# A change to a kernel

A Trainium2 kernel in Tile. Each change is traced through the code before it is run; then its result is given, and at the end why.

## The inputs

From the reference program:

~~~python
D_MODEL = 1024
BATCH = 1
SEQ = 512
DEPTH = 2
GRID_W = 64
CTX_LEN = 256
N_EVEN = (DEPTH + 1) // 2
N_ODD = DEPTH // 2
N_SUB = 3
N_MOD = 3 * N_SUB
D_FF = ((8 * D_MODEL // 3) + 255) // 256 * 256
FFN_RES = 0.5
LRU_WIDTH = D_MODEL // 2
LRU_BW = 64
LRU_BLOCKS = LRU_WIDTH // LRU_BW
LRU_C = 8.0
CONV_W = 4
WIN_HD = 64
WIN_HEADS = (D_MODEL // 2) // WIN_HD
WIN_KV = WIN_HEADS // 4
WIN_G = WIN_HEADS // WIN_KV
WINDOW = 128
GLB_HD = 128
GLB_HEADS = D_MODEL // GLB_HD
GLB_KV = GLB_HEADS // 4
GLB_G = GLB_HEADS // GLB_KV
Q_BLOCK = 128
ROPE_THETA = 10000.0
EPS = 1e-6
EVEN_SPLITS = (LRU_WIDTH, LRU_WIDTH, WIN_HEADS * WIN_HD, WIN_KV * WIN_HD, WIN_KV * WIN_HD)
ODD_SPLITS = (GLB_HEADS * GLB_HD, GLB_KV * GLB_HD, GLB_KV * GLB_HD)
EVEN_IN = sum(EVEN_SPLITS)
ODD_IN = sum(ODD_SPLITS)
EVEN_OUT = LRU_WIDTH + WIN_HEADS * WIN_HD
ODD_OUT = GLB_HEADS * GLB_HD
kernel_name = 'hybrid_dit_rglru_window_axial_block'
~~~

The reference program's inputs, by name, type and shape:

~~~text
x: float32 [1, 512, 1024]
c: float32 [1, 1024]
ctx: float32 [1, 256, 1024]
c_ctx: float32 [1024]
w_ada: float32 [2, 1024, 9216]
b_ada: float32 [2, 9216]
norm_pre: float32 [2, 3, 1024]
norm_post: float32 [2, 3, 1024]
ffn_w_gate: float32 [2, 2, 1024, 2816]
ffn_w_up: float32 [2, 2, 1024, 2816]
ffn_w_down: float32 [2, 2, 2816, 1024]
even_w_in: float32 [1, 1024, 1792]
even_conv_w: float32 [1, 4, 512]
even_conv_b: float32 [1, 512]
lru_w_a: float32 [1, 2, 8, 64, 64]
lru_b_a: float32 [1, 2, 512]
lru_w_x: float32 [1, 2, 8, 64, 64]
lru_b_x: float32 [1, 2, 512]
lru_lambda: float32 [1, 2, 512]
attn_sink: float32 [1, 8]
even_w_out: float32 [1, 1024, 1024]
odd_w_in: float32 [1, 1024, 1536]
odd_q_norm: float32 [1, 128]
odd_k_norm: float32 [1, 128]
odd_w_out: float32 [1, 1024, 1024]
~~~

## The kernel

This version passes the check below. Parts that the changes do not touch are left out, as marked.

~~~python
import numpy as np
import concourse.bass as bass
import concourse.tile as tile
from concourse import mybir
F32 = mybir.dt.float32
F32R = mybir.dt.float32r
AF = mybir.ActivationFunctionType
ALU = mybir.AluOpType
AX = mybir.AxisListType
P = 128
D = 1024
KD = D // P
T = 512
CTX = 256
DFF = 2816
NF = DFF // P
EPS = 1e-6
CH = 384
class Net:
    STAG = 4
    def __init__(self, tc, a, out, stop=99):
        self.tc, self.nc, self.a, self.out, self.stop = tc, tc.nc, a, out, stop
    def run(self):
        tc = self.tc
        with tc.tile_pool(name="sb", bufs=1) as sb, \
             tc.tile_pool(name="dr", bufs=1, space=bass.MemoryType.DRAM) as self.dp:
            self.cp = self.ws = self.up = self.bp = self.sb = sb
            self.pools, self.bg, self.later, self.rests = [], [], [], []
            self.pps = self.psum_pool("ps")
            self.psum_phase()
            self.consts()
            self.body()
            while self.pools:
                self.pools.pop().__exit__(None, None, None)
    def psum_pool(self, name):
        self.pools.append(self.tc.tile_pool(name=name, bufs=1, space=bass.MemoryType.PSUM, reuse_waits="tile"))
        return self.pools[-1].__enter__()
    def psum_phase(self, all=False):
        while len(self.pools) > (0 if all else 1):
            self.pools.pop().__exit__(None, None, None)
        self.nph = getattr(self, "nph", 0) + 1
        self.accs = 4 if all else 3
        self.pp = self.psum_pool(f"psum{self.nph}")
    def consts(self):
        nc, cp, a = self.nc, self.cp, self.a
        self.ident = cp.tile([P, P], F32, name="ident")
        nc.gpsimd.dma_start(self.ident, a["ident"])
        self.sc = cp.tile([P, KD, 32], F32, name="sc")
        nc.sync.dma_start(self.sc, a["cvec"])
        nc.scalar.activation(self.sc, self.sc, AF.Silu)
        self.mhalf = cp.tile([P, 8], F32, name="mhalf")
        nc.vector.memset(self.mhalf, -0.5)
        self.gpre = cp.tile([P, 6, KD], F32, name="gpre")
        nc.gpsimd.dma_start(self.gpre, a["gpre"])
        self.identr = cp.tile([P, P], F32R, name="identr")
# ... lines 56 to 58 left out
    def c3(self, shape, dt, name):
        return self.sb.tile(shape, dt, tag="c3", bufs=23, name=name)
    def late(self, ins):
        return self.tc.keep_in_program_order(ins)
    def ps(self, name):
        return self.pps.tile([P, 512], F32, tag="ps", bufs=2, name=name)
    def acc(self, name):
        return self.pp.tile([P, 1024], F32, tag="acc", bufs=self.accs, name=name)
    def ada(self, p):
        for _ in self.ada_steps(p):
            pass
    def tick(self, n=1):
        while n and self.bg:
            try:
                next(self.bg[0])
                n -= 1
            except StopIteration:
                self.bg.pop(0)
    def flush(self):
        self.tick(1 << 30)
    def ada_steps(self, p):
        nc, cp = self.nc, self.cp
        acc = self.adatile(f"ada{p}")
        for k in range(KD):
            raws = []
            for b in range(2):
                l, j = divmod(2 * p + b, 9)
                src, name = self.a["w_ada"][l, k * P:(k + 1) * P, j * D:(j + 1) * D], f"wa{p}_{k}{b}"
                if p > 2 or (p == 0 and k > 5):
                    for h in range(2):
                        if p == 0:
                            raws.append(self.c3([P, 512], F32, f"{name}{h}"))
                        else:
                            raws.append(self.ws.tile([P, 512], F32, tag=("whi", "wlo")[h], bufs=8, name=f"{name}{h}"))
# ... lines 93 to 96 left out
                t = self.spare.pop(0) if self.spare else self.ws.tile([P, D], F32, tag="raw", bufs=3, name=name)
# ... lines 98 to 105 left out
        adt = self.bp.tile([P, 2, 512], F32, tag="bu", bufs=2, name=f"adt{p}")
# ... lines 107 to 110 left out
        if any(k != 2 for k in kinds):
# ... lines 112 to 114 left out
            cols = cp.tile([P, 4, 2, 4], F32, name=f"cols{p}")
            nc.vector.tensor_copy(cols, tp.rearrange("p (q g w) -> p g w q", q=4, g=4)[:, :, 0:2, :])
            for b in range(2):
# ... lines 118 to 121 left out
                elif kinds[b] == 1:
                    gs = cp.tile([P, 2, 2, 4], F32, name=f"gs{i}")
# ... lines 124 to 128 left out
        for b in range(2):
# ... lines 130 to 135 left out
            gd = self.dp.tile([2, D], F32, name=f"gd{i}")
# ... lines 137 to 140 left out
    def load_gate(self, i, ctx=True):
        g = []
        for v in range(2 if ctx else 1):
            t = self.bp.tile([P, D], F32, tag=f"G{v}", name=f"G{i}_{v}")
            self.nc.gpsimd.dma_start(t, self.growd[i][v:v + 1, :].to_broadcast([P, D]))
            g.append(t)
        return g
    def raw(self, src, name):
        t = self.ws.tile([P, src.shape[-1]], F32, tag="raw", bufs=3, name=name)
        self.nc.sync.dma_start(t, src)
        return t
    def weights(self, src, name):
        raw = self.raw(src, name)
        n = src.shape[-1]
        return [self.split(raw[:, i:min(i + 512, n)], f"{name}_{i}") for i in range(0, n, 512)]
    def wtile(self, s, n, name):
        return self.ws.tile([P, n], F32R, tag="w" + s, bufs=8, name=name + s)
    def split(self, src, name):
        hi, lo = (self.wtile(s, src.shape[-1], name) for s in ("hi", "lo"))
        self.halves(hi, lo, src)
        return hi, lo
    def halves(self, hi, lo, src, eng=None):
        self.nc.scalar.activation(hi, src, AF.Copy)
        (eng or self.nc.vector).tensor_sub(lo, src, hi.bitcast(F32))
    def mm3(self, out, ah, al, bh, bl, first, last):
        mm = self.nc.tensor.matmul
        mm(out, lhsT=ah, rhs=bh, start=first, stop=False)
        mm(out, lhsT=ah, rhs=bl, start=False, stop=False)
        mm(out, lhsT=al, rhs=bh, start=False, stop=last)
    def rms_r(self, ss, n, name):
        nc = self.nc
        v = self.bp.tile([P, 1], F32, tag="tiny", bufs=12, name=name + "v")
        nc.vector.tensor_scalar(v, ss, 1.0 / n, EPS, op0=ALU.mult, op1=ALU.add)
        r = self.bp.tile([P, 1], F32, tag="tiny", bufs=12, name=name + "r")
        nc.gpsimd.tensor_tensor(r, v, self.mhalf[:, 0:1], op=ALU.pow)
        return r
    def new_u(self, nm, sizes=(CH, CH)):
        return [[self.up.tile([P, KD, n], F32R, tag=f"u{c}{s}", name=f"u{nm}_{c}{s}") for s in "hl"]
                for c, n in enumerate(sizes)]
    def make_u(self, x, z, t, i_shift, u, c, j, sums, name, early=None):
# ... lines 181 to 190 left out
        else:
            ut = bp.tile([P, KD, P], F32, tag="bu", bufs=2, name=name + "ut")
# ... lines 193 to 206 left out
    def junk(self, name):
        return self.bp.tile([P, D], F32, tag="junk", bufs=1, name=name + "q")
    def normed(self, x, z, name):
        nc = self.nc
        ss = self.bp.tile([P, 1], F32, tag="tiny", bufs=12, name=name + "ss")
        nc.scalar.activation(self.junk(name) if x is z else z, x, AF.Square, accum_out=ss)
        r = self.rms_r(ss, D, name)
        nc.gpsimd.tensor_scalar(z, x, r[:, 0:1], 1.0, op0=ALU.mult, op1=ALU.mult)
    def turned(self, tp, z, h):
        for q in range(4):
            k = 4 * h + q
            self.nc.tensor.transpose(tp[:, q * P:(q + 1) * P], z[:, k * P:(k + 1) * P], self.ident)
        return tp
    class Sums:
        def __init__(self, net, u, n, nm):
            self.net, self.u, self.n, self.nm = net, u, n, nm
            self.first, self.parts = {}, []
        def prepare(self):
            nc = self.net.nc
            for j in range(self.n // P):
                self.first[j] = [self.net.c3([P, 4, P], F32, f"b{h}{j}_{self.nm}") for h in range(2)]
                for h in range(2):
                    hi, lo = (x[:, 4 * h:4 * h + 4, j * P:(j + 1) * P].bitcast(F32) for x in self.u[0])
                    nc.gpsimd.tensor_add(self.first[j][h], hi, lo)
        def add(self, j, ut, z):
            nc = self.net.nc
            x1, x3 = (z[:, h * 512:(h + 1) * 512].rearrange("p (k n) -> p k n", k=4) for h in range(2))
            b11, b21 = self.first[j]
            b12, b22 = ut
            nc.vector.tensor_sub(x1, b12, b11)
            nc.gpsimd.tensor_sub(x3, b12, b22)
            nc.vector.tensor_sub(b11, b22, x1)
            nc.gpsimd.tensor_sub(b21, b21, b11)
            self.parts.append((j, (x1, b11, x3)))
        def most(self):
            self.tt = [[[self.net.c3([P, 2, self.n], F32R, f"t{i}{e}{q}_{self.nm}") for q in range(2)] for e in "hl"] for i in range(3)]
            for j, xs in self.parts:
                js = slice(j * P, (j + 1) * P)
                for (hi, lo), x in zip(self.tt, xs):
                    for q in range(2):
                        self.net.halves(hi[q][:, :, js], lo[q][:, :, js], x[:, 2 * q:2 * q + 2])
        def last(self):
            for j, (_, x) in self.first.items():
                self.net.halves(*(self.u[1][e][:, 0:4, j * P:(j + 1) * P] for e in range(2)), x)
    def boundary(self, t, y, g, xsrc, xdst, nxt, name):
        nc, bp = self.nc, self.bp
        g = g[1 if t < 2 else 0]
        y1 = bp.tile([P, D], F32, tag="by", bufs=3, name=name + "y")
        junk = self.junk(name)
        cut = [slice(0, 512), slice(512, D)]
        ss = bp.tile([P, 2], F32, tag="ss", bufs=6, name=name + "s")
# ... lines 258 to 263 left out
        def rest():
            x = bp.tile([P, D], F32, tag="bx", bufs=2, name=name + "x")
            nc.gpsimd.dma_start(x, xsrc(t))
            for c in cut if nxt is None else [slice(0, D)]:
                nc.vector.scalar_tensor_tensor(x[:, c], y1[:, c], r[:, 0:1], x[:, c], op0=ALU.mult, op1=ALU.add)
                if nxt is None:
                    nc.sync.dma_start(xdst(t)[:, c], x[:, c])
            if nxt is not None:
                nc.gpsimd.dma_start(xdst(t), x)
                self.make_u(x, y1, t, *nxt, name + "u")
        return rest
    def ffn(self, l, s, u, sums, tiles, gate, finish, hook=None, joint=False):
        nc = self.nc
        n = len(tiles[0]) * P
        hd = self.dp.tile([NF, P, 2 * n], F32, name=f"hd{l}{s}")
        h, w = {}, {}
        def weights(f):
            return [self.weights(self.a["wgu"][l, s, f, b], f"w{l}{s}{f}{b}") for b in range(2)]
        def products(f, c):
# ... lines 283 to 310 left out
            def lhs(k, c=c):
                t = self.c3([P, 2 * n if joint else n], F32, f"hr{l}{s}{c}_{k}")
                nc.sync.dma_start(t, hd[k] if joint else hd[k][:, c * n:(c + 1) * n])
                if not joint:
                    return self.hilo(t, f"hh{l}{s}{c}_{k}")
                hl = [self.c3([P, 2 * n], F32R, f"hh{l}{s}{e}_{k}") for e in "hl"]
                self.halves(*hl, t)
                return hl
# ... lines 319 to 321 left out
    def strassen(self, l, s, u, sums, n, hd, joint):
        nc = self.nc
        b11, b21, b12, b22 = ([[u[c][e][:, 4 * r + k] for k in range(4)] for e in range(2)] for c in range(2) for r in range(2))
        t1, t2, t3 = ([[x[e][k // 2][:, k % 2] for k in range(4)] for e in range(2)] for x in sums.tt)
        t4 = b12
        sums.last()
        def product(out, a, b, first):
            for k in range(4):
                ks = slice(k * P, (k + 1) * P)
                ah, al, bh, bl = a[0][:, ks], a[1][:, ks], b[0][k], b[1][k]
                mm = lambda x, y, **kw: nc.tensor.matmul(out, lhsT=x, rhs=y, skip_group_check=True, **kw)
                mm(ah, bh, start=first and k == 0, stop=False)
                mm(ah, bl, start=False, stop=False)
                mm(al, bh, start=False, stop=k == 3)
        def job(p, b, h):
# ... lines 337 to 347 left out
            y, z, x, y2 = (self.pp.tile([P, 512], F32, tag=t, bufs=2, name=f"{t}{i}{nm}")[:, 0:n]
                           for i, t in enumerate(("py", "pz", "px", "py")))
            self.tick()
            cp = [self.c3([P, 2, n], F32, f"cp{nm}{i}") for i in range(2)]
            def copy(i, src):
                t = cp[i // 2][:, i % 2]
                nc.scalar.activation(t, src, AF.Copy)
                return t
            def out(f, c, acc, t):
                hc = h[f][:, c * n:(c + 1) * n]
                nc.vector.tensor_add(t, acc, t)
                if b == 0:
                    nc.scalar.activation(hc, t, AF.Silu)
                else:
                    nc.vector.tensor_mul(hc, t, hc)
            product(x, a11, b11, True)
            u1 = copy(0, x)
            product(y, a12, b21, True)
            out(0, 0, y, u1)
            product(z, s1, t1, True)
            u5 = copy(1, z)
            product(x, s2, t2, False)
            u2 = copy(2, x)
            product(z, s4, b22, False)
            out(0, 1, z, u2)
            product(y2, a22, t4, True)
            u4 = copy(3, y2)
            product(x, s3, t3, False)
            out(1, 1, x, u5)
            out(1, 0, x, u4)
        self.psum_phase()
        for p in range(1, NF // 2):
            h = [self.c3([P, 2 * n], F32, f"h{l}{s}_{2 * p + e}") for e in range(2)]
            for b in range(2):
                job(p, b, h)
# ... lines 383 to 385 left out
    def type2(self, nm, nk, lhs, nt, wsrc, finish, n=D, hook=None):
        nc = self.nc
        accs = [self.acc(f"{nm}a{j}") for j in range(nt)]
        last = []
        for k in range(nk):
            if k % 2 and self.later:
                self.later.pop(0)()
            if hook and k == nk // 2:
                hook()
            e = (k, self.weights(wsrc(k), f"{nm}w{k}"), lhs(k))
            self.rest()
            if k < nk - self.STAG:
                for j in range(nt):
                    self.t2mm(accs[j], e, j, nk, n)
            else:
                last.append(e)
        for j in range(nt):
            for half in [0, 512] if nt == 4 and j == 3 else [None]:
                for e in last:
                    self.t2mm(accs[j], e, j, nk, n, half)
            finish(j, accs[j])
    def rest(self):
        while self.rests:
            self.rests.pop(0)()
    def t2mm(self, acc, e, j, nk, n, half=None):
        mm = self.nc.tensor.matmul
        k, w, x = e
        js = slice(j * P, (j + 1) * P)
        for xi, ws in ((0, (0, 1)), (1, (0,))):
            for wi in ws:
                for h in range(0, n, 512) if half is None else [half]:
                    mm(acc[:, h:min(h + 512, n)], lhsT=x[xi][:, js], rhs=w[h // 512][wi], start=(k == 0 and xi == 0 and wi == 0),
                       stop=(k == nk - 1 and xi == 1))
    def type1(self, nm, src, nf, u, finish):
        for f0 in range(0, nf, 3):
            fs = range(f0, min(f0 + 3, nf))
            w = [self.weights(src(f), f"{nm}w{f}") for f in fs]
            self.rest()
            acc = [self.acc(f"{nm}a{f}") for f in fs]
            for c in range(2):
                for f in fs:
                    for k in range(KD):
                        ks = slice(k % 4 * P, (k % 4 + 1) * P)
                        wh, wl = w[f - f0][k // 4]
                        self.mm3(acc[f - f0][:, c * 512:c * 512 + CH], wh[:, ks], wl[:, ks],
                                 u[c][0][:, k, :], u[c][1][:, k, :], k == 0, k == KD - 1)
            for f in fs:
                finish(f, acc[f - f0])
    def hilo(self, src, name):
        n = src.shape[-1]
        t = self.c3([P, 2, n], F32R, name)
        self.nc.scalar.activation(t[:, 0], src, AF.Copy)
        self.nc.vector.tensor_sub(t[:, 1], src, t[:, 0].bitcast(F32))
        return t[:, 0], t[:, 1]
    def even_consts(self):
        nc, sb, a = self.nc, self.sb, self.a
        cw = sb.tile([P, 4, 5], F32, name="cw")
        self.late(nc.gpsimd.dma_start(cw, a["conv"]))
        gb = sb.tile([P, 16], F32, name="gb")
        self.late(nc.gpsimd.dma_start(gb, a["lrub"]))
        rope = self.c3([P, 2, 4, 64], F32, "rope")
        self.late(nc.gpsimd.dma_start(rope, a["rope_win"]))
        mask = self.c3([P, 2, P], F32, "mask")
        self.late(nc.gpsimd.dma_start(mask, a["mask"]))
        maskr = sb.tile([P, 2, P], F32R, name="maskr")
        nc.vector.tensor_copy(maskr, mask)
        sink = sb.tile([P, 8], F32, name="sink")
        self.late(nc.gpsimd.dma_start(sink, a["sink"].to_broadcast([P, 8])))
        nsink = sb.tile([P, 8], F32, name="nsink")
        nc.vector.tensor_scalar(nsink, sink, -1.0, None, op0=ALU.mult)
        self.ec = (cw, gb, rope, maskr, sink, nsink) + self.softplus8(a["lam"])
    def even(self, u, gate_i, finish):
        nc, sb, a = self.nc, self.sb, self.a
        cw, gb, rope, maskr, sink, nsink, nsp, psp = self.ec
        xc = []
        def conv(f, acc):
            xa = sb.tile([P, 774], F32, tag="by", bufs=3, name=f"xa{f}")
            for lo, hi in ((0, 2), (258, 261), (773, 774)):
                self.late(nc.gpsimd.memset(xa[:, lo:hi], 0.0))
            nc.scalar.activation(xa[:, 2:258], acc[:, 0:256], AF.Copy)
            nc.scalar.activation(xa[:, 261:389], acc[:, 256:384], AF.Copy)
            nc.scalar.activation(xa[:, 389:773], acc[:, 512:896], AF.Copy)
            x = self.c3([P, 768], F32, f"xc{f}")
            for t in range(4):
                for o, i, n in ((0, 0, 256), (256, 259, 512)):
                    if t == 0:
                        nc.vector.tensor_scalar(x[:, o:o + n], xa[:, i:i + n], cw[:, f, 0:1], cw[:, f, 4:5], op0=ALU.mult, op1=ALU.add)
                    else:
                        nc.vector.scalar_tensor_tensor(x[:, o:o + n], xa[:, i + t:i + t + n], cw[:, f, t:t + 1], x[:, o:o + n],
                                                       op0=ALU.mult, op1=ALU.add)
            xc.append(x)
        self.type1("xa", lambda f: a["wi1"][f], 4, u, conv)
        hs = [self.c3([P, 768], F32, f"hs{f}") for f in range(4)]
        def lru(f):
            gw = self.c3([P, 4, P], F32, f"gw{f}")
            self.late(nc.gpsimd.dma_start(gw, a["lruw"][f]))
            g = {}
            for d in range(2):
                for w in range(2):
                    acc = self.acc(f"lg{f}{d}{w}")
                    for c in range(2):
                        nc.tensor.matmul(acc[:, c * 512:c * 512 + CH], lhsT=gw[:, 2 * d + w, :],
                                         rhs=xc[f][:, c * CH:(c + 1) * CH], start=True, stop=True)
                    s = self.c3([P, 768], F32, f"lr{f}{d}{w}")
                    e = (d * 2 + w) * 4 + f
                    ins = nc.scalar.activation(s.rearrange("p (c n) -> p c n", c=2),
                                               acc.rearrange("p (c n) -> p c n", c=2)[:, :, 0:CH], AF.Sigmoid, bias=gb[:, e:e + 1])
                    if not g:
                        self.late(ins)
                    g[d, w] = s
            av, q = {}, {}
            for d in range(2):
                df = d * 4 + f
                av[d] = sb.tile([P, 768], F32, tag="bx", bufs=2, name=f"la{f}{d}")
                ins = nc.scalar.activation(av[d], g[d, 0], AF.Exp, scale=nsp[:, df:df + 1])
                if d == 0:
                    self.late(ins)
                nc.scalar.activation(g[d, 0], g[d, 0], AF.Tanh, scale=psp[:, df:df + 1])
                nc.gpsimd.tensor_mul(g[d, 1], g[d, 1], xc[f])
                q[d] = sb.tile([P, 768], F32, tag="by", bufs=3, name=f"lq{f}{d}")
                nc.vector.tensor_mul(q[d], av[d], av[d])
                nc.vector.scalar_tensor_tensor(g[d, 0], q[d], 1.0, g[d, 0], op0=ALU.add, op1=ALU.mult)
            for d in range(2):
                ins = nc.scalar.activation(g[d, 0], g[d, 0], AF.Sqrt)
                if d == 0:
                    self.late(ins)
                nc.vector.tensor_mul(g[d, 1], g[d, 1], g[d, 0])
            op = dict(op0=ALU.mult, op1=ALU.add)
            nc.vector.tensor_tensor_scan(hs[f], av[0], g[0, 1], 0.0, **op)
            rv = lambda x, lo, hi: x[:, lo:hi][:, ::-1]
            b, o = g[1, 1], q[1]
            nc.vector.tensor_tensor_scan(rv(o, 0, 256), rv(av[1], 0, 256), rv(b, 0, 256), 0.0, **op)
            nc.vector.tensor_tensor_scan(rv(o, 256, 768), rv(av[1], 256, 768), rv(b, 256, 768), o[:, 0:1], **op)
            nc.vector.tensor_add(hs[f], hs[f], o)
        ya = []
        def gate(f, acc):
            g = self.c3([P, 768], F32, f"ya{f}")
            nc.scalar.activation(g.rearrange("p (c n) -> p c n", c=2), acc.rearrange("p (c n) -> p c n", c=2)[:, :, 0:CH], AF.Copy)
            ya.append(g)
        for f in range(4):
            lru(f)
            self.type1(f"ga{f}", lambda _: a["wi1"][4 + f], 1, u, gate)
        kt = [[self.c3([P, 768], F32R, f"kt{s}{v}") for v in range(2)] for s in "hl"]
        qs, vs = {}, {}
        qst = {}
        def roped(src, t, name):
            nh = 10
            o = self.c3([P, nh * 64], F32, name)
            if t < 2:
                nc.scalar.activation(o, src, AF.Copy)
                return o
            t2 = self.c3([P, nh * 64], F32, name + "s")
            bc = lambda x: x.unsqueeze(1).to_broadcast([P, nh, x.shape[-1]])
            s3, o3 = src.rearrange("p (h d) -> p h d", h=nh), o.rearrange("p (h d) -> p h d", h=nh)
            t3 = t2.rearrange("p (h d) -> p h d", h=nh)
            nc.vector.tensor_mul(o3, s3, bc(rope[:, 0, t - 2, :]))
            nc.vector.tensor_mul(t3[:, :, 0::2], s3[:, :, 1::2], bc(rope[:, 1, t - 2, 0::2]))
            nc.vector.tensor_mul(t3[:, :, 1::2], s3[:, :, 0::2], bc(rope[:, 1, t - 2, 1::2]))
            nc.gpsimd.tensor_add(o, o, t2)
            return o
        def qkv(t, acc):
            qk = roped(acc[:, 0:640], t, f"qk{t}")
            q, k = qk[:, 0:512], qk[:, 512:640]
            qp = sb.tile([P, 8, 2, 64], F32R, tag="bu", bufs=2, name=f"qp{t}")
            q3 = q.rearrange("p (h d) -> p h d", h=8)
            nc.scalar.activation(qp[:, :, 0, :], q3, AF.Copy)
            nc.vector.tensor_sub(qp[:, :, 1, :], q3, qp[:, :, 0, :].bitcast(F32))
            kp = sb.tile([P, 2, 2, 2, 64], F32R, tag="bu", bufs=2, name=f"kp{t}")
            k3 = k.rearrange("p (h d) -> p h d", h=2)
            for e in range(2):
                nc.scalar.activation(kp[:, 0, :, e, :], k3, AF.Copy)
            for e in range(2):
                nc.vector.tensor_sub(kp[:, 1, :, e, :], k3, kp[:, 0, :, e, :].bitcast(F32))
            if t % 3 == 0:
                qst["v"] = self.c3([P, 3, 2, 2, 64], F32R, f"vt{t}")
                qst["q"] = sb.tile([P, 3, 8, P], F32R, tag=("u0h", "u0l")[t // 3], name=f"qt{t}")
            vt = qst["v"][:, t % 3]
            v3 = acc[:, 640:768].rearrange("p (h d) -> p h d", h=2)
            nc.scalar.activation(vt[:, :, 0, :], v3, AF.Copy)
            nc.vector.tensor_sub(vt[:, :, 1, :], v3, vt[:, :, 0, :].bitcast(F32))
            vs[t] = vt
            qt = qst["q"][:, t % 3]
            for h in range(2):
                tp = self.ps(f"qT{t}{h}").bitcast(F32R)
                for e in range(4):
                    nc.tensor.transpose(tp[:, e * P:(e + 1) * P], qp[:, 4 * h + e], self.identr)
                nc.scalar.activation(qt[:, 4 * h:4 * h + 4, :], tp.bitcast(F32), AF.Copy)
            qs[t] = qt
            tp = self.ps(f"kT{t}").bitcast(F32R)
            for e in range(4):
                nc.tensor.transpose(tp[:, e * P:(e + 1) * P], kp[:, e // 2, e % 2], self.identr)
            for s in range(2):
                for h in range(2):
                    o = (2 * s + h) * P
                    nc.scalar.activation(kt[s][h][:, t * P:(t + 1) * P], tp[:, o:o + P].bitcast(F32), AF.Copy)
        def gelu():
            for f in range(4):
                self.late(nc.scalar.activation(ya[f], ya[f], AF.Gelu_apprx_tanh))
                nc.vector.tensor_mul(ya[f], ya[f], hs[f])
        for c in range(2):
            if c == 1:
                gelu()
            self.type2(f"qkv{c}", KD, lambda k: (u[c][0][:, k, :], u[c][1][:, k, :]), 3,
                       lambda k: a["even_w_in"][k * P:(k + 1) * P, D:], lambda j, acc: qkv(3 * c + j, acc), n=768)
        ott = sb.tile([P, 2, 4, CH], F32, tag="u1l", name="ott")
        self.ptb = [sb.tile([P, 3, 2, 512], F32R, tag="u1h", name="ptb"), 0]
        self.attention([self.win_group(t, kv, qs[t], kt, vs, sink, nsink, maskr,
                                       ott[:, t // 3, :, (t % 3) * P:(t % 3 + 1) * P]) for t in (0, 2, 3, 4, 1, 5) for kv in range(2)], 1)
        g = self.load_gate(*gate_i)
        for c in range(2):
            def lhs(k, c=c):
                src = ya[k][:, c * CH:(c + 1) * CH] if k < 4 else ott[:, c, k - 4, :]
                return self.hilo(src, f"oh{c}{k}")
            self.type2(f"eo{c}", KD, lhs, 3, lambda k: a["even_w_out"][k * P:(k + 1) * P, :],
                       lambda j, acc, c=c: finish(c, j, acc, g))
    def softplus8(self, src):
        nc, sb = self.nc, self.sb
        new = lambda n: sb.tile([P, 8], F32, name="sp" + n)
        lam, ab, e, pl, mx, nsp, psp = (new(n) for n in ("l", "a", "e", "p", "m", "n", "o"))
        self.late(nc.gpsimd.dma_start(lam, src))
        nc.vector.tensor_scalar(mx, lam, -1.0, 0.0, op0=ALU.mult, op1=ALU.max)
        nc.vector.scalar_tensor_tensor(ab, mx, 2.0, lam, op0=ALU.mult, op1=ALU.add)
# ... lines 608 to 612 left out
        nc.vector.tensor_mul(s2, s, s)
        self.late(nc.vector.memset(pl, 1.0 / 17))
        for n in (15, 13, 11, 9, 7, 5, 3, 1):
            nc.vector.tensor_mul(pl, pl, s2)
# ... lines 617 to 621 left out
        return nsp, psp
    def pt(self, tp):
        b, n = self.ptb
        self.ptb[1] = (n + 1) % 3
        self.nc.scalar.activation(b[:, n, 0], tp, AF.Copy)
        self.nc.vector.tensor_sub(b[:, n, 1], tp, b[:, n, 0].bitcast(F32))
        return b[:, n, 0], b[:, n, 1]
    def attention(self, groups, lag):
        self.psum_phase()
        self.adatile = lambda name: self.pp.tile([P, 512], F32, tag="b", bufs=1, name=name)
        ahead = [lambda G=G, g=g: G.scores(g) for G in groups for g in range(4)]
        for _ in range(6):
            ahead.pop(0)()
        due = []
        def values():
            G, i, p = due.pop(0)
            if i == 0:
                G.begin()
            G.pv(i, p)
            if i == len(G.keys) - 1:
                G.end()
        for cur in groups:
            for e in range(max(4, len(cur.keys))):
                if ahead and e < 4:
                    ahead.pop(0)()
                if e < len(cur.keys):
                    due.append((cur, e, cur.turn(e)))
                if len(due) > lag:
                    values()
                if e in (0,2,3):
                    self.tick()
        while due:
            values()
        self.flush()
        self.psum_phase()
        self.adatile = self.ps
    def win_group(self, t, kv, q, kt, vs, sink, nsink, maskr, ot):
        nc, sb = self.nc, self.sb
        mm = nc.tensor.matmul
        n = t - 2
        keys = [0, 1] if t < 2 else [0, 1] + [2 + m for m in range(max(0, n - 1), min(3, n + 1) + 1)]
        nk = len(keys)
        runs = []
        for i, kk in enumerate(keys):
            if i % 4 and keys[i - 1] == kk - 1:
                runs[-1][2] += 1
            else:
                runs.append([i, kk, 1])
        mk = {}
        if t >= 2:
            mk = {keys.index(2 + n + e): (e + 1) // 2 for e in (-1, 1) if 0 <= n + e < 4}
        sm = sb.tile([P, 3, 4], F32, tag="sm", bufs=3, name=f"sm{t}{kv}")
# ... lines 674 to 677 left out
        G = Group()
        G.keys = keys
        def scores(g):
            h = kv * 4 + g
            s = net.pp.tile([P, 1024], F32, tag="s", bufs=2, name=f"s{t}{h}")
            for i, kk, ln in runs:
                o = s[:, i * P:(i + ln) * P]
                ms = [j for j in range(i, i + ln) if j in mk]
                mm(o, lhsT=q[:, h, :], rhs=kt[0][kv][:, kk * P:(kk + ln) * P], start=True, stop=False)
                mm(o, lhsT=q[:, h, :], rhs=kt[1][kv][:, kk * P:(kk + ln) * P], start=False, stop=not ms)
                for j in ms:
                    mm(s[:, j * P:(j + 1) * P], lhsT=net.identr, rhs=maskr[:, mk[j], :], start=False, stop=j == ms[-1])
            mx = sb.tile([P, 1], F32, tag="mx", bufs=4, name=f"mx{t}{h}")
            nc.vector.reduce_max(mx, s[:, 0:nk * P], axis=AX.X)
            nc.vector.tensor_scalar(nm[:, g:g + 1], mx, -0.125, nsink[:, h:h + 1], op0=ALU.mult, op1=ALU.min)
            pr = net.c3([P, 640], F32, f"p{t}{h}")
            nc.scalar.activation(pr[:, 0:nk * P], s[:, 0:nk * P], AF.Exp, scale=0.125, bias=nm[:, g:g + 1], accum_out=den[:, g:g + 1])
            nc.scalar.activation(es[:, g:g + 1], sink[:, h:h + 1], AF.Exp, bias=nm[:, g:g + 1])
            nc.vector.tensor_add(den[:, g:g + 1], den[:, g:g + 1], es[:, g:g + 1])
            nc.vector.reciprocal(den[:, g:g + 1], den[:, g:g + 1])
            nc.gpsimd.tensor_scalar(pr[:, 0:nk * P], pr[:, 0:nk * P], den[:, g:g + 1], 1.0, op0=ALU.mult, op1=ALU.mult)
            pt.append(pr)
        def begin():
            G.av = net.pp.tile([P, 512], F32, tag="av", bufs=1, name=f"av{t}{kv}")
        def turn(i):
            tp = net.ps(f"pT{t}{kv}{i}")
            for g in range(4):
                nc.tensor.transpose(tp[:, g * P:(g + 1) * P], pt[g][:, i * P:(i + 1) * P], net.ident)
            return net.pt(tp)
        def pv(i, p):
            ph, pl = p
            w = vs[keys[i]][:, kv].rearrange("p e d -> p (e d)")
            mm(G.av, lhsT=w, rhs=ph, start=(i == 0), stop=False)
            mm(G.av, lhsT=w, rhs=pl, start=False, stop=(i == nk - 1))
        def end():
            a4 = G.av.rearrange("p (g q) -> p g q", g=4)
            sh = sb.tile([P, 2, P], F32, tag="junk", bufs=1, name=f"sh{t}{kv}")
            for e in range(2):
                me, other = slice(64 * e, 64 * e + 64), slice(64 - 64 * e, 128 - 64 * e)
                nc.scalar.activation(sh[me], a4[other, e::2, :], AF.Copy)
                nc.vector.tensor_add(ot[me, 2 * kv:2 * kv + 2, :], a4[me, e::2, :], sh[me])
        G.scores, G.begin, G.turn, G.pv, G.end = scores, begin, turn, pv, end
        return G
    def odd_consts(self):
        nc, a = self.nc, self.a
        gains = self.c3([P, 4, P], F32, "gains")
        for i in range(4):
            self.late(nc.gpsimd.dma_start(gains[:, i, :], a["qkgain"][i:i + 1, :].to_broadcast([P, P])))
        tab = []
        for t in range(4):
            rope = self.c3([P, 2, P], F32, f"rope2{t}")
            self.late(nc.gpsimd.dma_start(rope, a["rope_glb"][t]))
            tb = self.c3([P, 2, 2, P], F32, f"tab{t}")
            for w in range(2):
                nc.gpsimd.tensor_mul(tb[:, w], rope, gains[:, 2 * w:2 * w + 2, :])
            tab.append(tb)
        self.oc = (gains, tab)
    def odd(self, u, gate_i, finish):
        nc, sb, a = self.nc, self.sb, self.a
        gains, tab = self.oc
        kt = [[self.c3([P, 768], F32R, f"okt{s}{v}") for v in range(2)] for s in "hl"]
        qs, vs, rq = {}, {}, {}
        qtt = []
        sc = 128 ** -0.5
        def rms(src, nh, name):
            sq = sb.tile([P, nh, P], F32, tag="bu", bufs=2, name=name + "q")
            nc.scalar.activation(sq, src, AF.Square)
            ss = sb.tile([P, nh], F32, tag=f"oss{nh}", bufs=2, name=name + "s")
            nc.vector.reduce_sum(ss, sq, axis=AX.X)
            nc.vector.tensor_scalar(ss, ss, 1.0 / P, EPS, op0=ALU.mult, op1=ALU.add)
            r = sb.tile([P, nh], F32, name=name + "r")
            nc.gpsimd.tensor_tensor(r, ss, self.mhalf[:, 0:nh], op=ALU.pow)
            return r
        def roped(s3, t, nh, w, name):
            o = sb.tile([P, nh, P], F32, tag="bx", bufs=2, name=name + "o")
            t2 = sb.tile([P, nh, P], F32, tag="by", bufs=3, name=name + "t")
            bc = lambda x: x.unsqueeze(1).to_broadcast([P, nh, x.shape[-1]])
            tb = tab[t - 2][:, w]
            nc.vector.tensor_mul(o, s3, bc(tb[:, 0, :]))
            nc.vector.tensor_mul(t2[:, :, 0::2], s3[:, :, 1::2], bc(tb[:, 1, 0::2]))
            nc.vector.tensor_mul(t2[:, :, 1::2], s3[:, :, 0::2], bc(tb[:, 1, 1::2]))
            nc.vector.tensor_add(o, o, t2)
            return o
        def kvf(t, acc):
            s3 = acc[:, 0:256].rearrange("p (h d) -> p h d", h=2)
            vs[t] = self.hilo(acc[:, 256:512], f"ov{t}")
            r = rms(s3, 2, f"ok{t}")
            if t < 2:
                o = sb.tile([P, 2, P], F32, tag="bx", bufs=2, name=f"ok{t}o")
                for h in range(2):
                    nc.vector.scalar_tensor_tensor(o[:, h, :], s3[:, h, :], r[:, h:h + 1], gains[:, 2, :], op0=ALU.mult, op1=ALU.mult)
            else:
                o = roped(s3, t, 2, 1, f"ok{t}")
                for h in range(2):
                    nc.vector.tensor_scalar(o[:, h, :], o[:, h, :], r[:, h:h + 1], None, op0=ALU.mult)
            tp = self.ps(f"okT{t}")
            for h in range(2):
                nc.tensor.transpose(tp[:, h * P:(h + 1) * P], o[:, h, :], self.ident)
            ks = slice(t * P, (t + 1) * P)
            for h in range(2):
                t3 = tp[:, h * P:(h + 1) * P]
                nc.scalar.activation(kt[0][h][:, ks], t3, AF.Copy)
                nc.vector.tensor_sub(kt[1][h][:, ks], t3, kt[0][h][:, ks].bitcast(F32))
        def qf(t, acc):
            s3 = acc.rearrange("p (h d) -> p h d", h=8)
            o = roped(s3, t, 8, 0, f"oq{t}")
            r = rms(s3, 8, f"oq{t}")
            rn = sb.tile([P, 2, 8], F32, name=f"orq{t}")
            for e in range(2):
                nc.vector.tensor_scalar(rn[:, e, :], r, (sc, -sc)[e], None, op0=ALU.mult)
            rq[t] = rn
            qt = []
            for s in range(2):
                i = 2 * (t - 2) + s
                if i % 3 == 0:
                    qtt.append(sb.tile([P, 3, 8, P], F32R, tag=("u0h", "u0l", "u1h")[i // 3], name=f"oqt{i}"))
                qt.append(qtt[i // 3][:, i % 3])
            for h in range(2):
                tp = self.ps(f"oqT{t}{h}")
                for e in range(4):
                    nc.tensor.transpose(tp[:, e * P:(e + 1) * P], o[:, 4 * h + e, :], self.ident)
                hs = slice(4 * h, 4 * h + 4)
                t3 = tp.rearrange("p (h n) -> p h n", h=4)
                nc.scalar.activation(qt[0][:, hs, :], t3, AF.Copy)
                nc.vector.tensor_sub(qt[1][:, hs, :], t3, qt[0][:, hs, :].bitcast(F32))
            qs[t] = qt
        for kind, c in ("kv", 0), ("kv", 1), ("q", 0), ("q", 1):
            x0 = 2 if kind == "q" and c == 0 else 0
            lhs = lambda k: (u[c][0][:, k, x0 * P:], u[c][1][:, k, x0 * P:])
            cols = slice(0, D) if kind == "q" else slice(D, D + 512)
            fin = qf if kind == "q" else kvf
            self.type2(f"o{kind}{c}", KD, lhs, 3 - x0, lambda k: a["odd_w_in"][k * P:(k + 1) * P, cols],
                       lambda j, acc: fin(3 * c + x0 + j, acc), n=cols.stop - cols.start)
        self.ptb = [sb.tile([P, 3, 2, 512], F32R, tag="u1l", name="optb"), 0]
        ots = [[self.c3([P, 2, 2 * P], F32, f"oot{c}{i}") for i in range(4)] for c in range(2)]
        self.attention([self.glb_group(t, kv, qs[t], rq[t], kt, vs, ots[(t - 2) // 2], t % 2) for t in range(2, 6) for kv in range(2)], 2)
        g = self.load_gate(*gate_i)
        for c in range(2):
            self.type2(f"oo{c}", KD, lambda k: self.hilo(ots[c][k // 2][:, k % 2, :], f"ooh{c}{k}"), 2,
                       lambda k: a["odd_w_out"][k * P:(k + 1) * P, :], lambda j, acc: finish(c, j, acc, g))
    def glb_group(self, t, kv, q, rn, kt, vs, ot, j):
        nc, sb = self.nc, self.sb
        den = sb.tile([P, 3, 4], F32, tag="sm", bufs=3, name=f"osm{t}{kv}")[:, 0]
        net, pt = self, []
        class Group:
            keys = list(range(6))
        G = Group()
        def scores(g):
            h = kv * 4 + g
            s = net.pp.tile([P, 1024], F32, tag="s", bufs=2, name=f"os{t}{h}")
            for c in range(2):
                ks = slice(c * CH, (c + 1) * CH)
                net.mm3(s[:, c * 512:c * 512 + CH], q[0][:, h, :], q[1][:, h, :], kt[0][kv][:, ks], kt[1][kv][:, ks], True, True)
            s3 = s.rearrange("p (c n) -> p c n", c=2)[:, :, 0:CH]
            mx = sb.tile([P, 1], F32, tag="mx", bufs=4, name=f"omx{t}{h}")
            nc.vector.reduce_max(mx, s3, axis=AX.XY)
            nm = sb.tile([P, 1], F32, tag="onm", bufs=4, name=f"onm{t}{h}")
            nc.vector.tensor_mul(nm, mx, rn[:, 1, h:h + 1])
            pr = net.c3([P, 768], F32, f"op{t}{h}")
            nc.scalar.activation(pr.rearrange("p (c n) -> p c n", c=2), s3, AF.Exp, scale=rn[:, 0, h:h + 1], bias=nm,
                                 accum_out=den[:, g:g + 1])
            nc.vector.reciprocal(den[:, g:g + 1], den[:, g:g + 1])
            nc.gpsimd.tensor_scalar(pr, pr, den[:, g:g + 1], 1.0, op0=ALU.mult, op1=ALU.mult)
            pt.append(pr)
        def begin():
            G.av = net.pp.tile([P, 512], F32, tag="av", bufs=1, name=f"oav{t}{kv}")
        def turn(i):
            tp = net.ps(f"opT{t}{kv}{i}")
            for g in range(4):
                nc.tensor.transpose(tp[:, g * P:(g + 1) * P], pt[g][:, i * P:(i + 1) * P], net.ident)
            return net.pt(tp)
        def pv(i, p):
            ph, pl = p
            vh, vl = (v[:, kv * P:(kv + 1) * P] for v in vs[i])
            net.mm3(G.av, vh, vl, ph, pl, i == 0, i == 5)
        def end():
            a3 = G.av.rearrange("p (g q) -> p g q", g=4)
            for i in range(2):
                nc.scalar.activation(ot[2 * kv + i][:, :, j * P:(j + 1) * P], a3[:, 2 * i:2 * i + 2, :], AF.Copy)
        G.scores, G.begin, G.turn, G.pv, G.end = scores, begin, turn, pv, end
        return G
    def body(self):
        nc = self.nc
        tiles = [[0, 1, 2], [3, 4, 5]]
        a = self.a
        src0 = lambda t: a["ctx"][t * P:(t + 1) * P, :] if t < 2 else a["x"][(t - 2) * P:(t - 1) * P, :]
        self.spare = [self.sb.tile([P, D], F32, tag=t, bufs=b, name=f"spare{t}{i}") for t, b in (("bx", 2), ("bu", 2), ("G0", 1), ("G1", 1))
                       for i in range(b)]
        u = self.new_u("0")
        sums = self.Sums(self, u, CH, "0")
        mod = self.ada_steps(0)
        for _ in range(3):
            next(mod)
        zs = [self.bp.tile([P, D], F32, tag="by", bufs=3, name=f"z0_{t}") for t in range(3)]
        zt = [self.acc(f"zt{t}") for t in range(3)]
        for t in range(3):
            self.late(nc.sync.dma_start(zs[t], src0(t)))
        for t in range(3):
            self.normed(zs[t], zs[t], f"i{t}")
            for h in range(2):
                self.turned(zt[t][:, h * 512:(h + 1) * 512], zs[t], h)
        for _ in mod:
            pass
        for t in range(3):
            sums.first[t] = [self.c3([P, 4, P], F32, f"i{t}ut{h}") for h in range(2)]
            self.make_u(None, None, t, 0, u, 0, t, sums, f"i{t}", (zt[t], sums.first[t]))
        def second(t):
            z = self.bp.tile([P, D], F32, tag="by" if t == 2 else "bx", bufs=3 if t == 2 else 2, name=f"z0_{t + 3}")
            self.late(nc.sync.dma_start(z, src0(t + 3)))
            self.make_u(z, z, t + 3, 0, u, 1, t, sums, f"i{t + 3}")
        self.rests += [lambda t=t: second(t) for t in range(3)]
        xsrc = src0
        l1 = [[2, 3], [4, 5]]
        tl = [tiles, tiles, tiles, tiles, l1, l1]
        need = {0: (1, 2), 1: (3, 4, 5, 6), 2: (), 3: (), 4: (7, 8), 5: ()}
        for s in range(6):
            l, sub = divmod(s, 3)
            self.bg += [self.ada_steps(p) for p in need[s]]
            gate = (9 * l + 3 * sub + 2, s < 4)
            if s == 5 or s == self.stop:
                un, sn = None, None
                dst = (lambda t: self.out[t * P:(t + 1) * P, :]) if self.stop < 5 else (lambda t: self.out[(t - 2) * P:(t - 1) * P, :])
            else:
                un = self.new_u(f"{s + 1}", (CH, CH) if s < 4 else (256, 256))
                sn = self.Sums(self, un, un[0][0].shape[-1], f"{s + 1}") if s not in (0, 3) else None
                xd = self.dp.tile([6 * P, D], F32, name=f"xd{s}")
                dst = lambda t, xd=xd: xd[t * P:(t + 1) * P, :]
            def fin(c, j, acc, g, s=s, un=un, sn=sn, xsrc=xsrc, dst=dst):
                t = tl[s][c][j]
                nxt = None
                if un is not None:
                    c2, j2 = next((c2, m.index(t)) for c2, m in enumerate(tl[s + 1]) if t in m) if s != 3 else divmod(t, 3)
                    nxt = (9 * ((s + 1) // 3) + 3 * ((s + 1) % 3), un, c2, j2, sn)
                rest = self.boundary(t, acc, g, xsrc, dst, nxt, f"b{s}_{t}")
                self.later.append(rest) if c == 0 and un is not None else rest()
                if sn is not None and (c, j) == (0, len(tl[s][0]) - 1):
                    self.later.append(sn.prepare)
            if sub == 1:
                (self.even if l == 0 else self.odd)(u, gate, fin)
            else:
                self.ffn(l, sub // 2, u, sums, tl[s], gate, fin, {0: self.even_consts, 3: self.odd_consts}.get(s), s == 5)
            u, sums, xsrc = un, sn, dst
            if s == self.stop:
                return
def lay(i):
# ... lines 923 to 928 left out
    f["cvec"] = cv
    f["ident"] = np.eye(P, dtype=np.float32)
    f["gpre"] = i["norm_pre"].reshape(6, KD, P).transpose(2, 0, 1)
    f["w_ada"] = i["w_ada"]
# ... lines 933 to 948 left out
    f["w_down"] = i["ffn_w_down"]
    f["wi1"] = i["even_w_in"][0, :, 0:D].reshape(KD, P, KD, P).transpose(2, 1, 0, 3).reshape(KD, P, D)
    f["even_w_in"] = i["even_w_in"][0]
    f["even_w_out"] = i["even_w_out"][0]
# ... lines 953 to 978 left out
def kernel(**inputs):
# ... lines 980 to 983 left out
    for name, a in lay({k: np.asarray(v) for k, v in inputs.items()}).items():
        arrays[f"in_{name}_dram"] = a
        args[name] = nc.dram_tensor(f"in_{name}_dram", a.shape, mybir.dt.from_np(a.dtype), kind="ExternalInput").ap()
    out = nc.dram_tensor("out_0_dram", (T, D), F32, kind="ExternalOutput").ap()
# ... lines 988 to 992 left out
~~~

## The check

Each version is built for the chip and then run in the instruction-level simulator with its race detector on. The run must end, and the outputs must be finite and agree with the reference within bounds. A version can fail by a data race, a semaphore race, a deadlock, NaN or inf, wrong values, a read of memory that it has not written, or a refusal by the build. The simulator fills memory that was never written with NaN and refuses most reads of bytes that still belong to an earlier tile. Tile gives a tile its slot at its first write; tiles of one tag take their slots in the order in which the code first writes them, while other ready work may be reordered; a deadlock over slots is found when the kernel is built.

## Change 1, to the kernel above

~~~diff
--- before.py
+++ after.py
@@ -749,8 +749,8 @@
             nc.gpsimd.tensor_tensor(r, ss, self.mhalf[:, 0:nh], op=ALU.pow)
             return r
         def roped(s3, t, nh, w, name):
-            o = sb.tile([P, nh, P], F32, tag="bx", bufs=2, name=name + "o")
-            t2 = sb.tile([P, nh, P], F32, tag="by", bufs=3, name=name + "t")
+            o = sb.tile([P, nh, P], F32, tag="by", bufs=3, name=name + "o")
+            t2 = sb.tile([P, nh, P], F32, tag="bx", bufs=2, name=name + "t")
             bc = lambda x: x.unsqueeze(1).to_broadcast([P, nh, x.shape[-1]])
             tb = tab[t - 2][:, w]
             nc.vector.tensor_mul(o, s3, bc(tb[:, 0, :]))
@@ -786,31 +786,33 @@
             for e in range(2):
                 nc.vector.tensor_scalar(rn[:, e, :], r, (sc, -sc)[e], None, op0=ALU.mult)
             rq[t] = rn
-            qt = []
-            for s in range(2):
-                i = 2 * (t - 2) + s
-                if i % 3 == 0:
-                    qtt.append(sb.tile([P, 3, 8, P], F32R, tag=("u0h", "u0l", "u1h")[i // 3], name=f"oqt{i}"))
-                qt.append(qtt[i // 3][:, i % 3])
-            for h in range(2):
-                tp = self.ps(f"oqT{t}{h}")
-                for e in range(4):
-                    nc.tensor.transpose(tp[:, e * P:(e + 1) * P], o[:, 4 * h + e, :], self.ident)
-                hs = slice(4 * h, 4 * h + 4)
-                t3 = tp.rearrange("p (h n) -> p h n", h=4)
-                nc.scalar.activation(qt[0][:, hs, :], t3, AF.Copy)
-                nc.vector.tensor_sub(qt[1][:, hs, :], t3, qt[0][:, hs, :].bitcast(F32))
-            qs[t] = qt
-        for kind, c in ("kv", 0), ("kv", 1), ("q", 0), ("q", 1):
+            def turn():
+                qt = []
+                for s in range(2):
+                    i = (2 * (t - 3) if t > 2 else 6) + s
+                    if i % 3 == 0:
+                        qtt.append(sb.tile([P, 3, 8, P], F32R, tag=("u1h", "u1l", "u0h")[i // 3], name=f"oqt{i}"))
+                    qt.append(qtt[i // 3][:, i % 3])
+                for h in range(2):
+                    tp = self.ps(f"oqT{t}{h}")
+                    for e in range(4):
+                        nc.tensor.transpose(tp[:, e * P:(e + 1) * P], o[:, 4 * h + e, :], self.ident)
+                    hs = slice(4 * h, 4 * h + 4)
+                    t3 = tp.rearrange("p (h n) -> p h n", h=4)
+                    nc.scalar.activation(qt[0][:, hs, :], t3, AF.Copy)
+                    nc.vector.tensor_sub(qt[1][:, hs, :], t3, qt[0][:, hs, :].bitcast(F32))
+                qs[t] = qt
+            self.later.append(turn) if t > 2 else turn()
+        for kind, c in ("kv", 0), ("kv", 1), ("q", 1), ("q", 0):
             x0 = 2 if kind == "q" and c == 0 else 0
             lhs = lambda k: (u[c][0][:, k, x0 * P:], u[c][1][:, k, x0 * P:])
             cols = slice(0, D) if kind == "q" else slice(D, D + 512)
             fin = qf if kind == "q" else kvf
             self.type2(f"o{kind}{c}", KD, lhs, 3 - x0, lambda k: a["odd_w_in"][k * P:(k + 1) * P, cols],
                        lambda j, acc: fin(3 * c + x0 + j, acc), n=cols.stop - cols.start)
-        self.ptb = [sb.tile([P, 3, 2, 512], F32R, tag="u1l", name="optb"), 0]
+        self.ptb = [sb.tile([P, 3, 2, 512], F32R, tag="u0l", name="optb"), 0]
         ots = [[self.c3([P, 2, 2 * P], F32, f"oot{c}{i}") for i in range(4)] for c in range(2)]
-        self.attention([self.glb_group(t, kv, qs[t], rq[t], kt, vs, ots[(t - 2) // 2], t % 2) for t in range(2, 6) for kv in range(2)], 2)
+        self.attention([self.glb_group(t, kv, qs[t], rq[t], kt, vs, ots[(t - 2) // 2], t % 2) for t in (3, 4, 5, 2) for kv in range(2)], 2)
         g = self.load_gate(*gate_i)
         for c in range(2):
             self.type2(f"oo{c}", KD, lambda k: self.hilo(ots[c][k // 2][:, k % 2, :], f"ooh{c}{k}"), 2,
~~~

### Trace

1. The diff, hunk by hunk.
- Hunk 1, `roped` in `odd`: `o` moves to tag "by" (3 slots) and `t2` to tag "bx" (2 slots). Shape [P, nh, P] F32, nh = 2 or 8.
- Hunk 2a, `qf`: the transposes and `qt` writes go into a closure `turn`. The index becomes `i = (2*(t-3) if t > 2 else 6) + s`, and the tags become ("u1h","u1l","u0h"). `turn` is deferred through `self.later` for t > 2 and runs at once for t = 2. It touches PSUM tag "ps", `qtt` and `qs`.
- Hunk 2b: the call order becomes kv0, kv1, q1, q0.
- Hunk 2c: `ptb` moves from tag "u1l" to "u0l".
- Hunk 2d: the attention group order becomes t = 3, 4, 5, 2.

2. What is in `self.later` when `odd` starts (s = 4)? At s = 3, `fin` appends three `rest` closures for c = 0. `sn` is None, because s is in (0, 3). The loop of `ffn` that calls `type2` is left out. In any later `type2` call, `if k % 2 and self.later: self.later.pop(0)()` pops on odd k. Any leftover is also popped by kv0 at k = 1, 3, 5, 7, four pops for at most three entries. kv0, kv1 and `kvf` append nothing. The list is empty when q1 starts.

3. Do all deferred `turn` calls run, and in order? In q1, c = 1, x0 = 0 and nt = 3, so `fin(3*c + x0 + j, acc)` gives t = 3, 4, 5. These run after the k loop and append three closures. In q0, c = 0, x0 = 2, nt = 1 and nk = 8. The pops fall at k = 1 (t = 3), k = 3 (t = 4) and k = 5 (t = 5), and k = 7 finds the list empty. Then `finish(0, acc)` gives t = 2, whose `turn()` runs at once. All four `qs[t]` exist before the list for `self.attention` is built. Each closure holds the `o` and `t` of its own `qf` call, so the loop variable `c` does not reach it.

4. Indices into `qtt`.
- t = 3: i = 0, 1. i = 0 creates qtt[0] on "u1h".
- t = 4: i = 2, 3. i = 3 creates qtt[1] on "u1l".
- t = 5: i = 4, 5, both in qtt[1].
- t = 2: i = 6, 7. i = 6 creates qtt[2] on "u0h".

The append order 0, 3, 6 matches `i // 3`. The eight slices are distinct, and slice 2 of qtt[2] is neither written nor read. Each `qt[0][:, hs, :]` and `qt[1][:, hs, :]` is written for h = 0, 1, which covers all 8 heads before `scores` reads `q[0][:, h, :]`.

5. Can the one-slot u tags be freed when needed? The size is 3·8·128·4 = 12288 B, equal to u's 8·384·4 = 12288 B. qtt[0] is first written at q0, k = 1, and needs u[1][0] released. The readers of u[1] in `odd` are the matmuls of kv1 and q1, all traced before q0. q0 reads only `u[0][.][:, k, 256:]`. qtt[1] on "u1l" closes the same way. qtt[2] on "u0h" is first written after all `t2mm` calls of q0, the last readers of u[0][0], and those matmuls do not depend on qtt[2]. `ptb` on "u0l" is first written in `pt` during attention, after u[0][1] is finished. Each of the four tags gets one new tile: u1h, u1l, u0h, u0l.

6. The next user of these tags. `un = self.new_u("5", (256, 256))` is created before `odd` but takes its slot at its first write. That write is in `make_u`, which is left out. It is reached from the `rest` closures of `boundary`, all run in oo1, after `attention`, when the readers of `qtt` and `ptb` are all traced. The tiles' releases do not wait on `un`.

7. Tag "by", 3 slots. The `o` tiles for t = 3, 4, 5 now live until their deferred transposes, so all three slots are held at the end of q1. Earlier users are the kv `o` tiles (t = 2..5), read by transposes inside the same `kvf`, and `y1` of s = 3, whose `rest` closures are done by step 2. The fourth tile, o(t = 2), needs the slot of o(3). That slot is freed by turn(3), traced at q0, k = 1. turn(3) needs o(3), a "ps" slot and "u1h", and none of them depends on o(2). Nothing else between writes "by": the background `ada_steps(7, 8)` advance only through `tick`, which `type2` does not call. The size is at most 4096 B, the same as `y1`.

8. Tag "bx", 2 slots. `t2` is written by two strided multiplies that cover even and odd columns, then read by `tensor_add(o, o, t2)` in the same call. In `kvf` for t < 2, `o` stays on "bx" and is freed by its transposes. No more than one "bx" tile per call is live, and its readers never need a later "bx" tile. The size 4096 B equals `x` in `boundary`.

9. PSUM. `self.accs` is set by a `psum_phase` call in left-out `strassen` lines, to 3 or 4. With 3, q1 takes three "acc" tiles and q0 takes a fourth. Its first matmul, at k = 0, needs the slot of acc(t = 3). The readers of that tile are `roped` and `rms`, both still inside `qf` and not deferred. Its release needs o(3)'s "by" slot, t2's "bx" slot and a "bu" slot, none of which waits on q0. With "ps" at 2 slots, each `tp` is read by one ScalarE copy and one VectorE subtract into `qt`, whose slot is free by step 5. The transposes now sit between q0's matmuls on TensorE. They write "ps" tiles, which are different banks from the open accumulation. The Trainium skill, PSUM — Partial Sum Buffer, limits the clearing of written-bits to the bank of the output, so the q0 sums are undisturbed.

10. Attention order. For t = 3, 4, 5, 2, `ots[(t-2)//2], t % 2` gives (0,1), (1,0), (1,1), (0,0). All four halves are written, and `end` writes `ot[2*kv+i][:, :, j*P:(j+1)*P]` for both kv. The reads in oo0 and oo1 come after `attention`. The new first-write order on "c3" starts with ots[0] at the first `end`, then brings ots[1] in at groups three and four rather than five and six. Peak "c3" use: gains 1 (released after kv0), tab 4 (released after `roped` of t = 2), kt 4, vs 6, ots 8, which makes 18 long-lived tiles. `pr` takes up to 10 when fully ahead. In the passing order, groups 5 and 6 end with 18 held while the scores of groups 7 and 8 run. In the new order 18 are held earlier, from group 4's end. `turn` needs 4 `pr` tiles of one group, and 23 − 18 = 5 ≥ 4. The slots go in write order, so the oldest group's four tiles come first, and its turns, `pv` and `end` need no new "c3" slot once ots is placed. The last ots tiles are first written when six `pr` tiles were traced ahead. With lag 2, end(4) is traced at e = 1 of group 5, after scores of group 5 (4 tiles) and group 6 (4 tiles: g0, g1 earlier, g2, g3 at e = 0, 1). That needs 16 + 8 + 2 = 26 slots, above 23.

11. Following that count. At end(4), group 5 has done turns 0 and 1 only, so its four `pr` tiles stay live until turn 5. The held tiles are kt 4, vs 6, six ots tiles and eight `pr` tiles, which makes 24 before the two new ots tiles. Step 10's sum therefore already exceeds 23 at the eighth `pr`. In the passing order the first writes are ots[0][0:2] at end(1), ots[0][2:4] at end(2), ots[1][0:2] at end(5) and ots[1][2:4] at end(6). At end(5) the count is 10 + 4 + 8 + 2 = 24, over 23 as well, yet that code passes. The resolution is that ots tiles need not block. Only the order of first writes is fixed, and group 5's turns need no "c3" slot, so they run ahead, release four tiles, and let the waiting writes proceed. `ptb` slices and "av" then matter: turn(5,2) rewrites the `ptb` slice read by pv(4,5), which is already traced before it. turn(5,3) rewrites the slice read by pv(5,0), which needs "av" released by end(4), which needs new ots slots behind all eight `pr` tiles. For the passing end(5), 22 tiles are held and one is free. One ots tile is placed, the second needs a 24th slot, so the count must be one high somewhere: `self.tick` and the pops are unchanged, and at e = 1 `values()` pops (prev, 5) when `due` holds 3 entries, which confirms eight `pr`. The passing end(6) differs: only group 8's tiles remain, with 10 + 6 + 8 + 2 = 26, and it passes too. So the builder frees or reorders more than this count models, and the count does not decide.

12. Weighing. Indices, deferred order, u tags, "by", "bx" and PSUM close on printed lines. The "c3" count peaks at 26 in both orders, but the new order keeps all eight ots tiles live while more scores remain: 18 + 4 live + 4 ahead = 26, which only delays the ahead tiles. The riskiest new access is the write of qtt[0] on "u1h" inside q0, closed by the order `("q", 1), ("q", 0)`. A slot deadlock on "c3" is possible but not shown. The forecast is a pass.

Verdict before the run: it passes the check (chance of passing: 66 in 100).

### Result

The version deadlocked.

~~~text
DeadlockException: Deadlock detected!
Tile b4_4x_21649 (needed by I-21650, InstDMACopy from kernel.py::266) is waiting for a slot of tag 'bx' of pool 'sb' (bufs=2); all of that tag's slots are held by b4_2x_21410, b4_3x_21494.
Tile oot11_19925 (needed by I-20579, InstActivation from kernel.py::858) is waiting for a slot of tag 'c3' of pool 'sb' (bufs=23); all of that tag's slots are held by okth0_19050, okth1_19051, oktl0_19052, oktl1_19053, oot00_19920, oot01_19921, oot02_19922, oot03_19923, oot10_19924, op44_20257, op45_20295, op46_20352, op47_20389, op50_20416, op51_20454, op52_20527, op53_20564, ov0_19153, ov1_19185, ov2_19217, ov3_19341, ov4_19378, ov5_19415.
Tile oav41_20602 (needed by I-20603, InstMatmult from kernel.py::167) is waiting for a slot of tag 'av' of pool 'psum10' (bufs=1); all of that tag's slots are held by oav40_20427.
Tile opT415_20665 (needed by I-20666, InstMatmult from kernel.py::849) is waiting for a slot of tag 'ps' of pool 'ps' (bufs=2); all of that tag's slots are held by opT413_20633, opT414_20655.
Tile os56_20675 (needed by I-20676, InstMatmult from kernel.py::167) is waiting for a slot of tag 's' of pool 'psum10' (bufs=2); all of that tag's slots are held by os54_20580, os55_20618.
Tile oo0w4_0hi_21261 (needed by I-21263, InstActivation from kernel.py::163) is waiting for a slot of tag 'whi' of pool 'sb' (bufs=8); all of that tag's slots are held by oo0w0_0hi_21161, oo0w0_512hi_21165, oo0w1_0hi_21186, oo0w1_512hi_21190, oo0w2_0hi_21211, oo0w2_512hi_21215, oo0w3_0hi_21236, oo0w3_512hi_21240.
Tile oo0w7_21298 (needed by I-21299, InstDMACopy from kernel.py::150) is waiting for a slot of tag 'raw' of pool 'sb' (bufs=3); all of that tag's slots are held by oo0w4_21259, oo0w5_21272, oo0w6_21285.
Tile G17_0_24859 (needed by I-24860, InstDMACopy from kernel.py::145) is waiting for a slot of tag 'G0' of pool 'sb' (bufs=1); all of that tag's slots are held by G14_0_21155.
[cut]
~~~

## Trying a fix

At `end` of group (4,0) "c3" holds 4 `kt`, 6 `vs`, `oot00` to `oot03`, `oot10` and 8 `pr` (`op44` to `op47`, `op50` to `op53`): 23. `oot11` is the 24th. `oav40` waits for that `end`, `oav41` for `oav40`; so pv(0) of (4,1) cannot free the `ptb` slice that turn 3 rewrites, and `op44` to `op47` stay. In the old order all scores of the last kv = 0 group, (5,0), were traced by then, so `okth0` and `oktl0` were free. The order `(3, 4, 5, 2)` leaves (2,0) to read them. At the next `end` the sum is 26, so three slots are missing. Putting `ots[0]` on the idle 4096 B "bx" slots supplies four and keeps the order. The other printed waits follow; the message is cut.

~~~diff
--- before.py
+++ after.py
@@ -812,5 +812,6 @@
                        lambda j, acc: fin(3 * c + x0 + j, acc), n=cols.stop - cols.start)
         self.ptb = [sb.tile([P, 3, 2, 512], F32R, tag="u0l", name="optb"), 0]
-        ots = [[self.c3([P, 2, 2 * P], F32, f"oot{c}{i}") for i in range(4)] for c in range(2)]
+        ot0 = [sb.tile([P, 2, 2, 2 * P], F32, tag="bx", bufs=2, name=f"oot0{v}") for v in range(2)]
+        ots = [[x[:, i] for x in ot0 for i in range(2)], [self.c3([P, 2, 2 * P], F32, f"oot1{i}") for i in range(4)]]
         self.attention([self.glb_group(t, kv, qs[t], rq[t], kt, vs, ots[(t - 2) // 2], t % 2) for t in (3, 4, 5, 2) for kv in range(2)], 2)
         g = self.load_gate(*gate_i)
~~~

"c3" now peaks at 4 + 6 + 4 + 8 = 22 when an `end` writes `ots[1]`. Each "bx" tile is 2·2·256·4 = 4096 B, no larger than before. The first later "bx" writer is `b4_2x`, in a `rest` traced in oo1, after oo0 has read `ots[0]`. Left-out `ada_steps` lines might use "bx", though likely not. A fault hidden by the cut message remains possible; the count favours a pass. Chance of passing: 85 in 100.

The patched version passed the check.

The run confirms that moving `ots[0]` off "c3" closes the deadlock with deferred turns and order 3, 4, 5, 2 kept; the patched version was not run on a chip. The patch cures the fault. "idle" is false: the message shows `b4_2x` and `b4_3x` already on "bx"; those early loads must now wait for `ots[0]`'s reads. That `ada_steps` likely avoids "bx" was a guess at left-out lines. The 22 holds at an `end`, but it is not the peak of the traced code: at e = 3 of group 5 ten `pr` tiles are traced, which gives 4 + 6 + 4 + 10 = 24. There the newest `pr` can wait for group 5's remaining turns, because the `end` before it has its slots.

## Why change 1 failed

The rule comes from the code and the check's description: a tile takes its slot at its first write, in traced order within its tag, and holds it until its last access, for the tiles counted here a read. What protected `range(2, 6)` was that the scores ahead had already finished with kt tiles: two were free at the fifth `end` (2 + 6 + 4 + 8 + 2 = 22) and all four at the sixth (6 + 6 + 8 + 2 = 22).

On a chip. The build stops while the instructions are being ordered, so no program exists and nothing reaches a chip.

The trace in hindsight. Step 11 found the right cycle through `ptb` and "av", counted 24 for the passing order, then gave up: "the builder frees or reorders more than this count models". It assumed all four kt tiles live to the end, but `scores` reads only `kt[0][kv]` and `kt[1][kv]`. The last kv = 0 `scores` is the 28th entry of `ahead`, popped just before the passing end(5). The passing end(6) is 22, not 26, with the `pr` tiles of groups 7 and 8 live, so "only group 8's tiles remain" is false. Step 10's "groups 5 and 6 end with 18 held" is false too: 14 long-lived tiles are held at each of those two `end` calls (2 + 6 + 6, then 6 + 8).

Steps 10 and 11 counted the new order at end(4), but the shortage comes at end(3), which no step counted. Step 12's "peaks at 26 in both orders" and "only delays the ahead tiles" are false. Step 10's "23 − 18 = 5 ≥ 4" ignored the four ahead `pr` tiles written before `end`, and its "six `pr` tiles were traced ahead" is low: eight stand before that `end`. Step 11's "they run ahead, release four tiles" is false, because the copy out of a group's fourth `turn` waits on that group's first `pv`, which waits on the blocked `end`.

The room was in a tag that the trace had sized in step 8: the patched version puts four long-lived tiles on the two "bx" slots and passes.

To carry over. When a change reorders pipelined groups that share a fixed-slot tag, count the live tiles at each first write in both orders, releasing every tile at its own last access. A count above `bufs` is a deadlock only if the tiles that must be released first depend on the one that waits. The passing order also reaches 4 + 6 + 4 + 10 = 24 at e = 3 of group 5, where the newest `pr` merely waits for turns that do not need it. If the count exceeds `bufs` for the passing order too, find either the missed release or the release that does not depend on the waiting tile before setting the count aside.
